# A change to a kernel

A Trainium2 kernel in raw Bass for eight cores. Each change is traced through the code before it is run; then its result is given, and at the end why.

## The inputs

From the reference program:

~~~python
D_MODEL = 1024
BATCH = 1
SEQ = 2048
DEPTH = 1
CONV_WIDTH = D_MODEL
CONV_K = 3
MLA_HEADS = 8
QK_NOPE = 128
QK_ROPE = 64
V_HEAD = 128
Q_LORA = 384
KV_LORA = 256
MLA_WIDTH = MLA_HEADS * V_HEAD
ROPE_THETA = 10000.0
Q_BLOCK = 128
EPS = 1e-6
_SEGMENTS = [CONV_WIDTH, CONV_WIDTH, CONV_WIDTH, CONV_WIDTH,
             Q_LORA, KV_LORA, QK_ROPE, MLA_WIDTH,
             D_MODEL, D_MODEL]
N_IN = int(sum(_SEGMENTS))
SPLIT_POINTS = [int(v) for v in np.cumsum(_SEGMENTS)[:-1]]
kernel_name = "hybrid_conv_mla_gated_merge"
_drawn_inputs = setup_inputs
def setup_inputs(seed: int = 0) -> dict:
    key = jax.random.key(seed)
    ks = jax.random.split(key, 20)
    f32 = jnp.float32
    def w(k, shape, fan_in):
        return jax.random.normal(k, shape, f32) * (fan_in ** -0.5)
    def gain(k, shape):
        return 1.0 + 0.01 * jax.random.normal(k, shape, f32)
    x = jax.random.normal(ks[0], (BATCH, SEQ, D_MODEL), f32)
    c = jax.random.normal(ks[1], (BATCH, D_MODEL), f32)
    positions = jnp.broadcast_to(jnp.arange(SEQ, dtype=jnp.int32)[None, :], (BATCH, SEQ))
    return {
        "x": x,
        "c": c,
        "positions": positions,
        "w_ada": w(ks[2], (DEPTH, D_MODEL, 3 * D_MODEL), D_MODEL) * 0.1,
        "b_ada": 0.01 * jax.random.normal(ks[3], (DEPTH, 3 * D_MODEL), f32),
        "g_pre": gain(ks[4], (DEPTH, D_MODEL)),
        "w_in": w(ks[5], (DEPTH, D_MODEL, N_IN), D_MODEL),
        "conv_w": w(ks[6], (DEPTH, CONV_K, CONV_WIDTH), CONV_K),
        "w_conv_out": w(ks[7], (DEPTH, CONV_WIDTH, D_MODEL), CONV_WIDTH),
        "g_q": gain(ks[8], (DEPTH, Q_LORA)),
        "w_uq": w(ks[9], (DEPTH, Q_LORA, MLA_HEADS * (QK_NOPE + QK_ROPE)), Q_LORA),
        "g_kv": gain(ks[10], (DEPTH, KV_LORA)),
        "w_ukv": w(ks[11], (DEPTH, KV_LORA, MLA_HEADS * (QK_NOPE + V_HEAD)), KV_LORA),
        "w_mla_out": w(ks[12], (DEPTH, MLA_WIDTH, D_MODEL), MLA_WIDTH),
        "w_out": w(ks[13], (DEPTH, D_MODEL, D_MODEL), D_MODEL),
        "g_post": gain(ks[14], (DEPTH, D_MODEL)),
    }
def setup_inputs(seed=0):
    import zlib
    import numpy as np
    out = dict(_drawn_inputs(seed))
    spreads = {}
    factors = {'b_ada': 5.474,
     'g_pre': 8.0,
     'g_q': 22.993,
     'w_uq': 6.15,
     'g_kv': 24.445,
     'w_ukv': 3.416,
     'w_mla_out': 3.444,
     'g_post': 64.0}
    for name, (base, spread) in spreads.items():
        noise = np.random.default_rng([zlib.crc32(name.encode()), seed]).standard_normal(out[name].shape)
        drawn = base * np.exp(spread * noise) if base else spread * noise
        out[name] = __import__('jax').numpy.asarray(drawn.astype(out[name].dtype))
    for name, factor in factors.items():
        out[name] = (out[name] * factor).astype(out[name].dtype)
    return out
~~~

## The kernel

This version passes the check below. Parts that the changes do not touch are left out, as marked.

~~~python
from contextlib import ExitStack
import numpy as np
import concourse.bass as bass
from concourse import mybir
CORES = 8
P = 128
SEQ, D = 2048, 1024
KD = D // P
SB = SEQ // P
RUN = P // CORES
OWN = SB * RUN
TB = OWN // P
CONV_K = 3
PAD = CONV_K - 1
HALO = SB * PAD
EXT = OWN + HALO
EXT_AT = [*range(0, EXT - P, P), EXT - P]
HEADS, NOPE, ROPE, VD = 8, 128, 64, 128
HALF = ROPE // 2
Q_LORA, KV_LORA = 384, 256
KQ, KL = Q_LORA // P, KV_LORA // P
KVW = KV_LORA + ROPE
EPS = 1e-6
ROPE_THETA = 10000.0
SCALE = float((NOPE + ROPE) ** -0.5)
MASKED = -3.0e38
CH = 512
# ... lines 28 to 31 left out
ACT = mybir.ActivationFunctionType
ALU = mybir.AluOpType
AX = mybir.AxisListType
C_BADA = 0
C_GPRE = C_BADA + 3 * KD
C_GQ = C_GPRE + KD
C_CONV = C_GQ + KQ
C_GPOST = C_CONV + CONV_K * KD
C_ROW = C_GPOST + KD
N_CST = C_ROW + 1
ROUND = 12582912.0
def _parts(x, bits, n):
    out = []
    for _ in range(n - 1):
        e = np.floor(np.log2(x))
        step = 2.0 ** (e - bits + 1)
        p = np.floor(x / step) * step
        out.append(float(p))
        x = x - p
    return out + [float(np.float32(x))]
TWO_PI = _parts(2.0 * np.pi, 8, 5)
TURN_STEPS = 2 + 2 * len(TWO_PI)
TAB_STEPS = 2 + 2 * TURN_STEPS + 1
TABLE = SB + TB
RAW = 4
RING, RING_F = 3, 5
RING_START = 6
START = RING + RING_START
AHEAD = 2
UNITS = []
TILES = []
FIRST = KQ + 4
H_GROUPS = [(0, 2), (2, 3), (3, 4), (4, 5), (5, 6), (6, 7), (7, 8)]
H_POOL = 7
BY_POOL = (2, 4)
START_LOW = {3: 0, 6: 1, 7: 2, 10: 3, 11: 4, 12: 5, 14: 6}
START_ROOT = 1
R_AT = 128
ADA_RAW = 7
START_LOADS = [("ada", 0), ("ada", 1), ("ada", 2), ("ada", 3), ("w1", 0), ("ada", 4), ("ada", 5), ("w1", 1), ("ada", 6),
               ("ada", 7), ("w1", 2), ("ada", 8), ("ada", 9), ("w1", 3), ("ada", 10), ("ada", 11), ("w1", 4), ("w1", 5),
               ("ada", 12), ("ada", 13), ("w1", 6), ("ada", 14), ("ada", 15), ("w1", 7), ("w1", 8)]
START_PRODUCTS = [(n, k) for n in range(3) for k in range(4)] + [(n, 4) for n in range(3)] + [(3, k) for k in range(5)] \
    + [(n, 5) for n in range(4)] + [(4, k) for k in range(6)] + [(5, k) for k in range(6)] + [(n, 6) for n in range(6)] \
    + [(6, k) for k in range(7)] + [(n, 7) for n in range(FIRST)]
EXTRA = {}
W_TILES = []
def _unit(kind, i, tile=None):
    if tile is not None and tile not in W_TILES:
        W_TILES.append(tile)
        TILES.append(tile)
    UNITS.append((kind, i, W_TILES.index(tile) if tile is not None else None))
def _plan():
    w1 = 0
    for j in range(KQ):
        _unit("qlat", j, ("w1", w1))
        w1 += 1
    for i in range(KD):
        for kind in "vcbz":
            _unit(kind, i, ("w1", w1))
            w1 += 1
            if (kind, i) == ("c", 1):
                _unit("qss", 0)
            if kind == "z" and i >= 1:
                TILES.append(("stat", 2 * (i - 1)))
                TILES.append(("stat", 2 * (i - 1) + 1))
    for kind in ("ga", "ya", "zz", "gb"):
        for j in range(KD):
            _unit(kind, j, ("w1", w1))
            w1 += 1
            if kind == "ga":
                TILES.append(("gate", j))
            if kind == "ya" and j < 2:
                TILES.append(("stat", SB - 2 + j))
            if kind == "ya" and j in (5, 6):
                _unit("gg", j - 5)
            if kind == "ga" and j in (1, 4, 7):
                _unit("kvb", j // 3)
    def keys(g):
        for a in (KL, *range(KL)):
            _unit("kt", (g, a))
    def queries(kind, half):
        for tb in range(TB):
            _unit(kind, (tb, half), ("qr", half) if kind == "qr" else None)
    for b in range(SB):
        _unit("kv", b, ("xt", b))
        if 4 <= b < SB - 1:
            EXTRA[len(UNITS) - 1] = [(b // 4 - 1, b % 4)]
        if b in (7, 11, 15):
            keys((b - 7) // 4)
        if b in (3, 7, 11, 15):
            for h in (b // 2 - 1, b // 2):
                _unit("q", h, ("uq", h // 2))
        if b in (6, 9):
            queries("qr", b // 8)
        if b in (8, 12):
            queries("qrt", b // 12)
    EXTRA[UNITS.index(("kv", SB - 1, W_TILES.index(("xt", SB - 1))))] = [(SB // 4 - 1, 0), (SB // 4 - 1, 1)]
    EXTRA[len(UNITS) - 1] = [(SB // 4 - 1, 2)]
    half = HEADS // 2
    for a, heads in ((0, range(half)), (0, range(half, HEADS)), (1, range(half, HEADS)), (1, range(half))):
        for h in heads:
            _unit("qt", (h, a), ("uk", h // 4))
        if (a, heads[0]) == (0, 0):
            keys(3)
_plan()
KW_BEHIND = [("w1", 20 + 4 * part) for part in range(KL + 1)]
LAST_GATE = [t for t in W_TILES if t[0] == "w1"][-1]
W_FINAL = len(W_TILES)
for _t in [("uv", i) for i in range(2)] + [("mo", i) for i in range(KD)] + [("wo", i) for i in range(KD)]:
    W_TILES.append(_t)
    TILES.append(_t)
UNIT_AT = {(kind, i): n for n, (kind, i, _) in enumerate(UNITS)}
TILE_AT = {t: s for s, t in enumerate(TILES)}
W_AT = {t: j for j, t in enumerate(W_TILES)}
LAST_USE = {}
for _n, (_, _, _j) in enumerate(UNITS):
    if _j is not None:
        LAST_USE[_j] = _n
N_UNITS = len(UNITS)
ROTARY = {}
for _kind, _i, _ in UNITS:
    if _kind == "qr":
        ROTARY[_i] = len(ROTARY)
def tile_width(t):
    kind = t[0]
    if kind in ("uq", "qr"):
        return 2 * Q_LORA
    return 1024
def latent_columns(i):
    n = ROPE if i == KL else P
    return slice(i * P, i * P + n), slice(i * D, i * D + KD * n), n
OL_PAIRS = [[], [0], [1], [2, 3]]
OL_EARLY = SB - 2
F_EARLY = 2
A_UNITS = [[0, 1, 2, 3], [4, 5], [6, 7]] + [[b] for b in range(8, SB)]
EXP_AHEAD = 2
CHUNKS, GROUPS = [], []
for _blocks in A_UNITS:
    _ch, _keys, _off = [], [], 0
    for _b in _blocks:
        for _c in range(_b // 4 + 1):
            _w = min(CH, (_b + 1) * P - _c * CH)
            _ch.append((_b, _c, len(_ch), _off + _c * CH, _w))
        _keys += [(_b, j, _off + j * P) for j in range(_b + 1)]
        _off += (_b + 1) * P
    CHUNKS.append(_ch)
    GROUPS.append([_keys[i:i + 4] for i in range(0, len(_keys), 4)])
CHUNK_N, BANK_USE = {}, {}
_uses = [0] * 4
# ... lines 182 to 186 left out
SCORE_USES = list(_uses)
SEGMENTS = {}
BLOCK_END = {}
# ... lines 190 to 195 left out
GROUP_N = {}
# ... lines 197 to 199 left out
GROUP_END = [max(s for (u, i, _), s in SEGMENTS.items() if GROUP_N[u, i] == n) for n in range(len(GROUP_N))]
def attention_steps():
    steps = [("scores", -1, i) for i in range(len(CHUNKS[0]))]
    late = []
    for u in range(len(A_UNITS)):
# ... lines 205 to 207 left out
        for i in range(max(len(GROUPS[u]) + 1, n_s)):
            if i < n_s:
                steps.append(("scores", u, i))
            if i < len(GROUPS[u]):
                steps.append(("turn", u, i))
# ... lines 213 to 221 left out
STEPS = attention_steps()
TURNS = {s[0:1] + s[1:]: n for n, s in enumerate(x for x in STEPS if x[0] in ("turn", "out"))}
P_LAST = {}
for _s, _n in TURNS.items():
    if _s[0] == "turn":
        P_LAST[_s[1]] = max(P_LAST.get(_s[1], 0), _n)
def build(nc, xo, xtok, pos, cst, crow, gkv, invf, hmask, wada, xall, xt, w1, kvw, uq, qr, uk, uv, mo, wo, out):
    with ExitStack() as ctx:
        sem = lambda name: ctx.enter_context(nc.semaphore(name))
        sems = lambda name, n: [sem(f"{name}{i}") for i in range(n)]
        psum = ctx.enter_context(nc.psum_tensor("psum", [P, 8, CH], F32))
        base = (nc.sbuf_base + 63) // 64 * 64
        def at(name, kib, shape, dt=F32):
            return nc.alloc_sbuf_tensor_at(name, [P] + list(shape), dt, offset=base + int(kib * 1024))
        ones = at("ones", 0, [P])
        ident = at("ident", 0.5, [P])
        ident_b = at("ident_b", 1, [P], BF16)
        mask_b = at("mask_b", 1.25, [P], BF16)
        consts = at("consts", 1.5, [N_CST])
        ada = at("ada", 1.8125, [3 * KD])
        a_col = at("a_col", 1.90625, [KD])
        g_col = at("g_col", 1.9375, [KD])
        scale_b = at("scale_b", 2.78125, [KD])
        x_ss = at("x_ss", 1.96875, [SB])
        r_tok = at("r_tok", 2.03125, [SB])
        st_t = at("st_t", 2.09375, [3, SB])
# ... lines 248 to 263 left out
        R = 13.5625
# ... lines 265 to 332 left out
        diag = at("diag", R + 76, [KD, P])
# ... lines 334 to 366 left out
        m_a_d = nc.dram_tensor("m_a_d", (P, KD, OWN), F32)
        zgate_d = nc.dram_tensor("zgate_d", (P, KD, OWN), F32)
        gate_b_d = nc.dram_tensor("gate_b_d", (P, KD, OWN), F32)
# ... lines 370 to 393 left out
        gate_done = sem("gate_done")
# ... lines 395 to 403 left out
        diag_ready = sem("diag_ready")
        stat_done = sem("stat_done")
        st_step = sem("st_step")
        st_root = sem("st_root")
# ... lines 408 to 460 left out
        def bank(n):
            return psum[:, n % 8, :]
        def wait_free(eng, n):
            eng.wait_ge(p_free[n % 8], n // 8 + 1)
        def free(ins, n):
            ins.then_inc(p_free[n % 8], 1)
        def unit(*key):
            return UNIT_AT[key]
        def w_split(j):
            if RING <= j < START:
                return start_hi[j - RING], start_lo[j - RING]
            if j < W_FINAL:
                slot = j if j < RING else (j - RING_START) % RING
                return w_hi[:, slot, :], w_lo[:, slot, :]
            f = j - W_FINAL
            return f_hi[:, f % RING_F, :], f_lo[:, f % RING_F, :]
# ... lines 477 to 491 left out
        def tile_in(eng, t):
            if t[0] == "ada":
                eng.wait_ge(ada_in[t[1] % ADA_RAW], 16 * (t[1] // ADA_RAW + 1))
                return ada_raw[t[1] % ADA_RAW][:]
            s = TILE_AT[t]
            eng.wait_ge(raw_in[s % RAW], 16 * (s // RAW + 1))
            return raw[:, s % RAW, 0:tile_width(t)]
        def stop_at(n):
            for m in range(n, -1, -1):
                if UNITS[m][2] is not None:
                    j = min(UNITS[m][2] + AHEAD, W_FINAL - 1)
                    if n < FIRST:
                        j = START + min(n, 1)
                    return TILE_AT[W_TILES[j]]
        ACT_UNITS = {}
        for n, (kind, i, _) in enumerate(UNITS):
# ... lines 508 to 510 left out
        def _(sp):
            def load_ada(i):
                if i >= ADA_RAW:
                    before = i - ADA_RAW
                    by_pool = sum(m <= before for m in BY_POOL)
                    if before in BY_POOL:
                        sp.wait_ge(prod_ready, by_pool)
                    else:
                        sp.wait_ge(ada_done, before + 1 - by_pool)
                sp.dma_start(ada_raw[i % ADA_RAW][:], wada[i]).then_inc(ada_in[i % ADA_RAW], 16)
            source = {"gate": wada, "stat": xall, "w1": w1, "xt": xt, "uq": uq, "qr": qr,
                      "uk": uk, "uv": uv, "mo": mo, "wo": wo}
            def load(s):
                kind, i = t = TILES[s]
                if s >= RAW:
                    before = TILES[s - RAW]
                    if before[0] == "gate":
                        sp.wait_ge(gate_done, before[1] + 1)
                    elif before[0] == "stat":
                        sp.wait_ge(stat_done, before[1] + 1)
                    else:
                        sp.wait_ge(wlo, W_AT[before] + 1)
                n = {"gate": 2 * KD + i}.get(kind, i)
                sp.dma_start(raw[:, s % RAW, 0:tile_width(t)], source[kind][n]).then_inc(raw_in[s % RAW], 16)
            sp.dma_start(consts[:], cst).then_inc(cst_in, 16)
            sp.dma_start(h_f[:], xo).then_inc(xo_in, 16)
            sp.dma_start(c_row[:], crow.to_broadcast([P, D])).then_inc(crow_in, 16)
# ... lines 538 to 546 left out
            for s, t in enumerate(TILES):
# ... lines 548 to 555 left out
                if t == LAST_GATE:
                    for j in range(KD):
                        wait_free(sp, unit("ya", j))
                        wait_free(sp, unit("zz", j))
                    sp.dma_start(m_a_d.ap(), m_a[:]).then_inc(ma_out, 16)
                    sp.dma_start(zgate_d.ap(), zgate[:]).then_inc(zg_out, 16)
                if t == ("xt", 4):
                    for j in range(KD):
                        wait_free(sp, unit("gb", j))
                    sp.dma_start(gate_b_d.ap(), gate_b[:]).then_inc(gb_out, 16)
                if t == ("mo", 0):
# ... lines 567 to 584 left out
        def subtract(eng, out_, x, hi):
            return eng.tensor_tensor(out_, x, hi.bitcast(F32), ALU.subtract)
        def latents(heads, late):
            blocks = slice(OL_EARLY, SB) if late else slice(0, OL_EARLY)
            cols = slice(blocks.start * RUN, blocks.stop * RUN)
            return (o_lat[:, :, heads, blocks].rearrange("p a h b r -> p a h (b r)"),
                    ol_hi[:, :, heads, cols], ol_lo[:, :, heads, cols])
        def latents_low(eng, heads, part, signal):
            x, hi, lo = latents(heads, part == HEADS // 2)
            eng.wait_ge(ol_hi_r, part + 1)
            subtract(eng, lo, x, hi).then_inc(signal, 1)
        def two_heads(pair):
            return slice(2 * pair, 2 * pair + 2)
        @blk.gpsimd
        def _(pool):
            pool.memset(ones[:], 1.0).then_inc(ready, 1)
            pool.memset(ident[:], 0.0).then_inc(ready, 1)
            pool.memset(ident_b[:], 0.0).then_inc(ready, 1)
            pool.wait_ge(ready, 3)
# ... lines 604 to 656 left out
            def product_of(m):
                x = tile_in(pool, ("ada", BY_POOL[m]))
                if m >= 1:
                    pool.wait_ge(ada_act, m)
                pool.tensor_tensor(product[:], x, c_row[:], ALU.mult).then_inc(prod_ready, 1)
            def h_low(k):
                pool.wait_ge(hhi_ready, k + 1)
                subtract(pool, h_lo[:, k, :], h_f[:, k, :], h_hi[:, k, :]).then_inc(hlo_p, 1)
# ... lines 665 to 676 left out
        def _(act):
# ... lines 678 to 682 left out
            def prepare(t):
                kind, i = t
                if kind == "stat":
                    x = tile_in(act, t)
                    if i >= 1:
                        act.wait_ge(stat_done, i)
                    act.activation(junk_a[:], x, ACT.Square, accum_out=x_ss[:, i:i + 1]).then_inc(stat_done, 1)
                elif t in W_AT:
                    j = W_AT[t]
                    x = tile_in(act, t)
                    w_buffer_free(act, j)
                    act.activation(w_split(j)[0][:, 0:tile_width(t)], x, ACT.Copy).then_inc(whi, 1)
            def product_sum(m):
                act.wait_ge(prod_ready, m + 1)
                column = BY_POOL[m] // 2 + KD * (BY_POOL[m] % 2)
                act.activation(product[:], product[:], ACT.Copy, accum_out=ada[:, column:column + 1]).then_inc(ada_act, 1)
            def h_block(k):
                g = [g for g, (first, end) in enumerate(H_GROUPS) if first <= k < end][0]
                act.wait_ge(col_step, 2 * g + 3)
                act.wait_ge(xr_ready, 1 + k // (KD // 2))
                for dst in (h_hi, h_f):
                    ins = act.activation(dst[:, k, :], h_f[:, k, :], ACT.Identity, bias=ada[:, k:k + 1],
                                         scale=a_col[:, k:k + 1])
                ins.then_inc(hhi_ready, 1)
            act.wait_ge(ro_step, 1)
            act.activation(r_o[:, 1, :], r_o[:, 0, :], ACT.Sqrt).then_inc(ro_root, 1)
            product_sum(0)
            prepare(W_TILES[0])
# ... lines 711 to 724 left out
            def y_high(i):
                act.wait_ge(y_ready, i + 1)
                act.activation(y_hi[:, i, :], y_t[:, i % 2, :], ACT.Copy).then_inc(yhi_r, 1)
            def key_extra(g, s):
                if s == 1:
                    act.wait_ge(lt_step, 5 * g + 1)
                    act.activation(kv_t[:, 1, 4 * g:4 * g + 4], kv_t[:, 0, 4 * g:4 * g + 4], ACT.Sqrt).then_inc(lt_root, 1)
                if s == 2:
                    four = slice(4 * (g % 2), 4 * (g % 2) + 4)
                    act.wait_ge(lat_n, 4 * g + 4)
                    act.activation(kn_hi[:, 4 * g:4 * g + 4, :], lat[:, four, 0:KV_LORA], ACT.Copy).then_inc(kn_hi_r, 1)
            place = START
            for n, (kind, i, _) in enumerate(UNITS):
                while place <= stop_at(n - 1 if n == unit("kv", SB - 1) else n):
                    prepare(TILES[place])
                    place += 1
                if kind == "qlat":
# ... lines 742 to 744 left out
                elif kind == "v":
                    if i == 2:
                        act.wait_ge(qs_step, 1)
                        act.activation(r_q[:, 1, :], r_q[:, 0, :], ACT.Sqrt).then_inc(qs_root, 1)
                    act.wait_ge(p_full, n + 1)
                    if i >= 2:
                        wait_free(act, unit("c", i - 2))
                    act.activation(v_t[:, i % 2, 0:OWN], bank(n)[:, 0:OWN], ACT.Copy).then_inc(u_act, 1)
                    if i == 3:
                        for k in range(KQ):
                            act.wait_ge(qn_f, k + 1)
                            act.activation(qn_hi[:, k, :], q_lat[:, k, :], ACT.Copy).then_inc(qn_hi_r, 1)
                elif kind == "c" and i == KD - 1:
                    act.wait_ge(tab_step, TAB_STEPS)
                    act.activation(s_half[:], ang[:], ACT.Sin, scale=0.5).then_inc(tab_sin, 1)
                    act.activation(sin_t[:], ang[:], ACT.Sin).then_inc(tab_sin, 1)
                elif kind == "b" and i >= 1:
                    y_high(i - 1)
                elif kind in ("z", "zz"):
                    act.wait_ge(p_full, n + 1)
                    if kind == "zz" and i < 2:
                        wait_free(act, unit("z", KD - 2 + i))
                    elif i >= 2:
                        wait_free(act, unit(kind, i - 2))
                    if kind == "z" and i >= 2:
                        act.wait_ge(y_ready, i - 1)
                    act.activation(sg_t[:, i % 2, :], bank(n)[:, 0:OWN], ACT.Sigmoid).then_inc(u_act, 1)
                elif kind in ("ga", "gb"):
                    if kind == "ga" and i == 2:
                        y_high(KD - 1)
                    act.wait_ge(p_full, n + 1)
                    dst = gate_a if kind == "ga" else gate_b
                    free(act.activation(dst[:, i, :], bank(n)[:, 0:OWN], ACT.Sigmoid), n)
                elif kind == "gg":
                    act.wait_ge(p_full, n + 1)
                    free(act.activation(gg[:, i * CH:(i + 1) * CH], bank(n), ACT.Copy), n)
                elif kind == "kvb":
                    cols, _, width = latent_columns(i)
                    act.wait_ge(p_full, n + 1)
                    free(act.activation(kv_bias[:, cols], bank(n)[:, 0:width], ACT.Copy), n)
                elif kind == "kv":
                    if i == 0:
                        act.wait_ge(st_step, 1)
                        act.activation(st_t[:, 1, :], st_t[:, 0, :], ACT.Sqrt).then_inc(st_root, 1)
                    wait_free(act, n)
                    if i >= 1:
                        act.wait_ge(lat_sq, i)
                    act.activation(junk_l[:], lat[:, i % 8, 0:KV_LORA], ACT.Square,
                                   accum_out=kv_ss[:, i:i + 1]).then_inc(lat_sq, 1)
                elif kind == "kt":
                    g, a = i
                    cols = slice(g * CH, (g + 1) * CH)
                    dst = kT_hi[:, a, cols] if a < KL else kr_hi[:, cols]
                    act.wait_ge(p_full, n + 1)
                    act.activation(dst, bank(n), ACT.Copy).then_inc(u_act, 1)
                elif kind == "q":
                    act.wait_ge(p_full, n + 1)
                    act.wait_ge(zg_out, 16)
                    act.wait_ge(ma_out, 16)
                    act.activation(qd_hi[:, i, :], bank(n)[:, 0:OWN], ACT.Copy).then_inc(u_act, 1)
                elif kind == "qrt":
                    tb, half = i
                    act.wait_ge(p_full, n + 1)
                    act.wait_ge(gb_out, 16)
                    dst = qr_s[:, 8 * tb:8 * tb + 8, 4 * half:4 * half + 4, :].rearrange("p b h r -> p h b r")
                    src = bank(n).rearrange("p (h b r) -> p h b r", h=4, b=8)
                    for h in range(4):
                        ins = act.activation(dst[:, h], src[:, h], ACT.Copy)
                    ins.then_inc(u_act, 1)
                elif kind == "qt":
# ... lines 815 to 818 left out
                    act.activation(qt_hi[:, a, :, h, :], bank(n)[:, 0:OWN].rearrange("p (b r) -> p b r", r=RUN),
                                   ACT.Copy).then_inc(u_act, 1)
                if n - 2 >= 0 and UNITS[n - 2][0] == "kvb":
                    part = UNITS[n - 2][1]
                    cols, part_i, _ = latent_columns(part)
# ... lines 824 to 828 left out
            def exponentials(u, first, end):
                for b, c, s_bank, off, w in CHUNKS[u][first:end]:
                    if c == 0:
                        act.wait_ge(nm_ready, b + 1)
                    if off == 0 and u >= 2:
                        act.wait_ge(t_full, P_LAST[u - 2] + 1)
                    act.activation(probs[:, u % 2, off:off + w], psum[:, s_bank, 0:w], ACT.Exp,
                                   bias=neg_max[:, b:b + 1], scale=SCALE,
                                   accum_out=row_sum[:, b, c:c + 1]).then_inc(s_free[s_bank], 1)
# ... lines 838 to 885 left out
            for tb in range(TB):
# ... lines 887 to 892 left out
                act.wait_ge(o_step, 6 * tb + 2)
                act.activation(o_t[:, tb, 1:2], o_t[:, tb, 0:1], ACT.Sqrt).then_inc(o_root, 1)
        @blk.vector
        def _(dve):
            def newton(r, root, mean, step, done):
                dve.reciprocal(r, root).then_inc(step, 1)
                dve.wait_ge(step, done + 1)
                dve.scalar_tensor_tensor(out=root, in0=r, scalar=-0.5, in1=r, op0=ALU.mult, op1=ALU.mult).then_inc(step, 1)
                dve.wait_ge(step, done + 2)
                dve.tensor_tensor(root, root, mean, ALU.mult).then_inc(step, 1)
                dve.wait_ge(step, done + 3)
                dve.scalar_tensor_tensor(out=r, in0=root, scalar=1.5, in1=r, op0=ALU.add, op1=ALU.mult).then_inc(step, 1)
                dve.wait_ge(step, done + 4)
            dve.wait_ge(ready, 6)
            dve.wait_ge(cst_in, 16)
            dve.tensor_scalar(mask_b[:], iota_f[:], consts[:, C_ROW:C_ROW + 1], MASKED, ALU.is_gt, ALU.mult).then_inc(ready, 1)
            def modulation(t, column, done):
                x = tile_in(dve, t)
                if done >= 1:
                    dve.wait_ge(ada_done if t[0] == "ada" else gate_done, done)
                dve.scalar_tensor_tensor(out=junk[:], in0=x, scalar=1.0, in1=c_row[:], op0=ALU.mult, op1=ALU.mult,
                                         accum_out=ada[:, column:column + 1])\
                   .then_inc(ada_done if t[0] == "ada" else gate_done, 1)
            def prepare(t):
                kind, i = t
                if kind == "gate":
                    modulation(t, 2 * KD + i, i)
                elif t in W_AT:
                    j = W_AT[t]
                    cols = slice(0, tile_width(t))
                    hi, lo = w_split(j)
                    dve.wait_ge(whi, j + 1)
                    subtract(dve, lo[:, cols], raw[:, TILE_AT[t] % RAW, cols], hi[:, cols]).then_inc(wlo, 1)
            dve.tensor_scalar(scale_b[:], consts[:, C_BADA + KD:C_BADA + 2 * KD], 1.0, None, ALU.add).then_inc(col_step, 1)
            dve.wait_ge(col_step, 1)
            summed = [0]
            for half in range(2):
                dve.wait_ge(sq_ready, half + 1)
                dve.tensor_reduce(sq_sum[:, half, :],
                                  squares[:, half * KD // 2:(half + 1) * KD // 2, :].rearrange("p k n -> p n k"),
                                  AX.X, ALU.add).then_inc(sqs_ready, 1)
            dve.wait_ge(sqs_ready, 2)
            dve.tensor_tensor(sq_sum[:, 0, :], sq_sum[:, 0, :], sq_sum[:, 1, :], ALU.add).then_inc(sqs_ready, 1)
            def h_columns(g):
                first, end = H_GROUPS[g]
                last = 2 * end - 1
                dve.wait_ge(ada_done, last + 1 - sum(i <= last for i in BY_POOL))
                if sum(i <= last for i in BY_POOL):
                    dve.wait_ge(ada_act, sum(i <= last for i in BY_POOL))
                m = slice(first, end)
                dve.tensor_tensor(ada[:, m], ada[:, m], consts[:, C_BADA + first:C_BADA + end], ALU.add)
                dve.tensor_tensor(a_col[:, m], ada[:, KD + first:KD + end], scale_b[:, m], ALU.add).then_inc(col_step, 1)
                dve.wait_ge(col_step, 2 * g + 2)
                dve.tensor_tensor(a_col[:, m], a_col[:, m], consts[:, C_GPRE + first:C_GPRE + end], ALU.mult).then_inc(col_step, 1)
            def normed(half):
                dve.wait_ge(rb_ready, 1)
                rows = slice(half * KD // 2, (half + 1) * KD // 2)
                dve.tensor_tensor(h_f[:, rows, :], h_f[:, rows, :],
                                  psum[:, 7, R_AT:R_AT + EXT].unsqueeze(1).to_broadcast([P, KD // 2, EXT]),
                                  ALU.mult).then_inc(xr_ready, 1)
            def h_low(m):
                dve.wait_ge(hhi_ready, m + 1)
                subtract(dve, h_lo[:, m, :], h_f[:, m, :], h_hi[:, m, :]).then_inc(hlo_d, 1)
            dve.wait_ge(crow_in, 16)
            for i in range(2 * KD):
                if i not in BY_POOL:
                    modulation(("ada", i), i // 2 + KD * (i % 2), summed[0])
                    summed[0] += 1
                if i == 0:
                    dve.wait_ge(ss_ready, 1)
                    dve.tensor_scalar(r_o[:, 0, :], psum[:, 7, 0:len(EXT_AT)], 1.0 / D, EPS, ALU.mult, ALU.add).then_inc(ro_step, 1)
                    dve.wait_ge(ro_root, 1)
                    newton(r_o[:, 2, :], r_o[:, 1, :], r_o[:, 0, :], ro_step, 1)
                    for b in range(len(EXT_AT)):
                        ins = dve.tensor_scalar(r_diag[:, b, :], ident[:], r_o[:, 2, b:b + 1], None, ALU.mult)
                    ins.then_inc(ro_step, 1)
                if i == START_ROOT:
                    normed(0)
                for g in range(len(H_GROUPS)):
                    if i == 2 * H_GROUPS[g][1] - (2 if 2 * H_GROUPS[g][1] - 1 in BY_POOL else 1):
                        h_columns(g)
                if i == KD - 1:
                    normed(1)
                if i in START_LOW:
                    prepare(W_TILES[START_LOW[i]])
            h_low(KD - 1)
            for j in range(FIRST, START):
                prepare(W_TILES[j])
            def y_low(i):
                dve.wait_ge(yhi_r, i + 1)
                subtract(dve, y_lo[:, i, :], y_t[:, i % 2, :], y_hi[:, i, :]).then_inc(ylo_r, 1)
            def key_extra(g, s):
                blocks = slice(4 * g, 4 * g + 4)
                four = slice(4 * (g % 2), 4 * (g % 2) + 4)
                if s == 0:
                    dve.wait_ge(lat_sq, 4 * g + 4)
                    dve.tensor_scalar(kv_t[:, 0, blocks], kv_ss[:, blocks], 1.0 / KV_LORA, EPS, ALU.mult, ALU.add).then_inc(lt_step, 1)
                if s == 1:
                    dve.wait_ge(lt_root, g + 1)
                    newton(kv_t[:, 2, blocks], kv_t[:, 1, blocks], kv_t[:, 0, blocks], lt_step, 5 * g + 1)
                    for b in range(4):
                        x = lat[:, 4 * (g % 2) + b, 0:KV_LORA]
                        dve.scalar_tensor_tensor(out=x, in0=x, scalar=kv_t[:, 2, 4 * g + b:4 * g + b + 1],
                                                 in1=gkv_row[:], op0=ALU.mult, op1=ALU.mult).then_inc(lat_n, 1)
                if s == (3 if g < SB // 4 - 2 else 2):
                    dve.wait_ge(kn_hi_r, g + 1)
                    subtract(dve, kn_lo[:, 4 * g:4 * g + 4, :], lat[:, four, 0:KV_LORA],
                             kn_hi[:, 4 * g:4 * g + 4, :]).then_inc(kn_lo_r, 1)
            place = START
            for n, (kind, i, _) in enumerate(UNITS):
                while place <= stop_at(n - 1 if n == unit("kv", SB - 1) else n):
                    prepare(TILES[place])
                    place += 1
                x = bank(n)[:, 0:OWN]
                if kind == "v":
                    if i == 6:
                        for k in range(KD):
                            ins = dve.tensor_scalar(b_bc[:, k, :], ones[:], ada[:, k:k + 1], None, ALU.mult)
                        ins.then_inc(bb_ready, 1)
                    if i == 2:
                        dve.wait_ge(qs_root, 1)
                        newton(q_sq[:, 0, :], r_q[:, 1, :], r_q[:, 0, :], qs_step, 1)
                        for k in range(KQ):
                            dve.scalar_tensor_tensor(out=q_lat[:, k, :], in0=q_lat[:, k, :],
                                                     scalar=consts[:, C_GQ + k:C_GQ + k + 1], in1=q_sq[:, 0, :],
                                                     op0=ALU.mult, op1=ALU.mult).then_inc(qn_f, 1)
                    if i == 4:
# ... lines 1020 to 1026 left out
                elif kind == "c":
# ... lines 1028 to 1037 left out
                    for tap in range(CONV_K):
                        col = C_CONV + tap * KD + i
                        w_tap, u = consts[:, col:col + 1], u_t[:, i % 2, :, tap:tap + RUN]
                        if tap == 0:
                            dve.tensor_scalar(cv, u, w_tap, None, ALU.mult).then_inc(cv_step, 1)
                        else:
                            dve.wait_ge(cv_step, 3 * i + tap)
                            dve.scalar_tensor_tensor(out=cv, in0=u, scalar=w_tap, in1=cv, op0=ALU.mult,
                                                     op1=ALU.add).then_inc(cv_step, 1)
                elif kind == "b":
                    dve.wait_ge(p_full, n + 1)
                    dve.wait_ge(cv_step, 3 * i + 3)
                    free(dve.tensor_tensor(cv_t[:, i % 2, :], x, cv_t[:, i % 2, :], ALU.mult), n)
                    if i >= 1:
                        y_low(i - 1)
                elif kind == "z":
                    dve.wait_ge(u_act, ACT_UNITS[n])
                    if i >= 2:
                        dve.wait_ge(ylo_r, i - 1)
                    free(dve.tensor_tensor(y_t[:, i % 2, :], x, sg_t[:, i % 2, :], ALU.mult), n)
                    wait_free(dve, n)
                    wait_free(dve, unit("b", i))
                    dve.tensor_tensor(y_t[:, i % 2, :], y_t[:, i % 2, :], cv_t[:, i % 2, :], ALU.mult).then_inc(y_ready, 1)
                    if i == KD - 1:
                        dve.wait_ge(y_ready, KD)
                elif kind == "ga" and i == 3:
                    y_low(KD - 1)
                elif kind == "ga" and i == 1:
                    dve.wait_ge(tab_sin, 2)
                    dve.scalar_tensor_tensor(out=cos_t[:], in0=s_half[:], scalar=-2.0, in1=s_half[:],
                                             op0=ALU.mult, op1=ALU.mult).then_inc(tab_sin, 1)
                    dve.wait_ge(tab_sin, 3)
                    dve.tensor_scalar(cos_t[:], cos_t[:], 1.0, None, ALU.add).then_inc(tab_sin, 1)
                    dve.wait_ge(tab_sin, 4)
                elif kind == "ya":
                    if i == 3:
                        dve.wait_ge(gate_done, KD)
                        dve.tensor_tensor(g_col[:], ada[:, 2 * KD:], consts[:, C_BADA + 2 * KD:C_BADA + 3 * KD],
                                          ALU.add).then_inc(diag_ready, 1)
                        dve.wait_ge(diag_ready, 1)
                        dve.tensor_tensor(g_col[:], g_col[:], consts[:, C_GPOST:C_GPOST + KD], ALU.mult).then_inc(diag_ready, 1)
                        dve.wait_ge(diag_ready, 2)
                        for k in range(KD):
                            ins = dve.tensor_scalar(diag[:, k, :], ident[:], g_col[:, k:k + 1], None, ALU.mult)
                        ins.then_inc(diag_ready, 1)
                    dve.wait_ge(p_full, n + 1)
                    wait_free(dve, unit("ga", i))
                    free(dve.tensor_tensor(m_a[:, i, :], x, gate_a[:, i, :], ALU.mult), n)
                elif kind == "zz":
                    dve.wait_ge(u_act, ACT_UNITS[n])
                    free(dve.tensor_tensor(zgate[:, i, :], x, sg_t[:, i % 2, :], ALU.mult), n)
                elif kind == "kvb":
                    _, part_i, width = latent_columns(i)
                    dve.wait_ge(p_full, n + 1)
                    for k in range(KD):
                        cols = kw_raw[:, part_i][:, k * width:(k + 1) * width]
                        ins = dve.tensor_scalar(cols, cols, a_col[:, k:k + 1], None, ALU.mult)
                    ins.then_inc(kw_scaled, 1)
                elif kind == "gb" and i == 6:
                    dve.wait_ge(stat_done, SB)
                    dve.tensor_scalar(st_t[:, 0, :], x_ss[:], 1.0 / D, EPS, ALU.mult, ALU.add).then_inc(st_step, 1)
                elif kind == "qss":
                    dve.wait_ge(p_full, n + 1)
                    free(dve.tensor_scalar(r_q[:, 0, :], x, 1.0 / Q_LORA, EPS, ALU.mult, ALU.add), n)
                    wait_free(dve, n)
                    dve.sem_inc(qs_step, 1)
                elif kind == "kv":
                    if i == 0:
                        dve.wait_ge(st_root, 1)
                        newton(r_tok[:], st_t[:, 1, :], st_t[:, 0, :], st_step, 1)
                        for j in range(KL + 1):
                            wait_free(dve, unit("kvb", j))
                        wait_free(dve, unit("zz", KD - 1))
                    if i >= 8 and i % 4 == 0:
                        dve.wait_ge(kn_lo_r, i // 4 - 1)
                        dve.wait_ge(kr_step, i // 4 - 1)
                    dve.wait_ge(p_full, n + 1)
                    free(dve.scalar_tensor_tensor(out=lat[:, i % 8, :], in0=bank(n)[:, 0:KVW], scalar=r_tok[:, i:i + 1],
                                                  in1=kv_bias[:], op0=ALU.mult, op1=ALU.add), n)
                elif kind == "kt":
                    g, a = i
                    cols = slice(g * CH, (g + 1) * CH)
                    hi, lo = (kT_hi[:, a, cols], kT_lo[:, a, cols]) if a < KL else (kr_hi[:, cols], kr_lo[:, cols])
                    dve.wait_ge(u_act, ACT_UNITS[n])
                    free(subtract(dve, lo, bank(n), hi), n)
                elif kind == "q":
                    dve.wait_ge(u_act, ACT_UNITS[n])
                    free(subtract(dve, qd_lo[:, i, :], x, qd_hi[:, i, :]), n)
                elif kind == "qr":
                    tb, half = i
                    q1 = x.rearrange("p (h d) -> p h d", h=4)[:, :, 0:HALF]
                    q2 = x.rearrange("p (h d) -> p h d", h=4)[:, :, HALF:ROPE]
                    c, s_ = (t[:, SB + tb, :].unsqueeze(1).to_broadcast([P, 4, HALF]) for t in (cos_t, sin_t))
                    dve.wait_ge(p_full, n + 1)
# ... lines 1132 to 1139 left out
                    for d in range(2):
                        dve.tensor_tensor(q_rope[tb][:, :, d * ROPE:d * ROPE + HALF], rt[:, 0], rt[:, 1], ALU.subtract)
                        ins = dve.tensor_tensor(q_rope[tb][:, :, d * ROPE + HALF:(d + 1) * ROPE], rt[:, 2], rt[:, 3], ALU.add)
                    ins.then_inc(rotated, 1)
                elif kind == "qrt":
                    tb, half = i
                    dve.wait_ge(u_act, ACT_UNITS[n])
                    rows = slice(ROPE, P)
                    src = bank(n).rearrange("p (h b r) -> p h b r", h=4, b=8)
                    dst = qr_s[:, 8 * tb:8 * tb + 8, 4 * half:4 * half + 4, :].rearrange("p b h r -> p h b r")
                    for h in range(4):
                        ins = subtract(dve, dst[rows, h], src[rows, h], dst[rows, h])
                    free(ins, n)
                elif kind == "qt":
# ... lines 1154 to 1159 left out
                    free(subtract(dve, qt_lo[:, a, :, h, :], x.rearrange("p (b r) -> p b r", r=RUN), qt_hi[:, a, :, h, :]), n)
                if n >= 3 and UNITS[n - 3][0] == "kvb":
                    part_n = UNITS[n - 3][1]
                    cols, part_i, _ = latent_columns(part_n)
# ... lines 1164 to 1169 left out
            def row_maximum(u, i):
# ... lines 1171 to 1178 left out
                if c > 0:
# ... lines 1180 to 1182 left out
                    dve.wait_ge(mx_step, maxima[0])
                dve.tensor_scalar(neg_max[:, b:b + 1], most, -SCALE, None, ALU.mult).then_inc(nm_ready, 1)
            def normalise(b):
                for c in range(b // 4 + 1):
                    s_bank, use = BANK_USE[b, c]
                    dve.wait_ge(s_free[s_bank], use + 1)
                dve.tensor_reduce(total[:, b:b + 1], row_sum[:, b, 0:b // 4 + 1], AX.X, ALU.add).then_inc(iv_step, 1)
                dve.wait_ge(iv_step, 2 * b + 1)
                dve.reciprocal(inverse[:, b:b + 1], total[:, b:b + 1]).then_inc(iv_step, 1)
                dve.wait_ge(iv_step, 2 * b + 2)
                dve.wait_ge(pv_done, BLOCK_END[b] + 1)
                if b >= 4:
                    dve.wait_ge(t_full, [k for s, k in TURNS.items() if s[0] == "out" and s[2] == b - 4][0] + 1)
                dve.tensor_scalar(o_n[:, b % 4, :], psum[:, 6 + b % 2, 0:KV_LORA], inverse[:, b:b + 1], None,
                                  ALU.mult).then_inc(acc_free, 1)
# ... lines 1198 to 1212 left out
            def gated_low(h):
                dve.wait_ge(og_hi_r, h + 1)
                subtract(dve, o_lo[:, h, :], o_g[:, h, :], o_hi[:, h, :]).then_inc(og_lo_r, 1)
            def gated(h):
                dve.wait_ge(f_full, h + 1)
                if h == 0:
                    dve.wait_ge(zg_in, 16)
                dve.tensor_tensor(o_g[:, h, :], psum[:, h % 4, 0:OWN], zgate2[:, h, :], ALU.mult).then_inc(f_free[h % 4], 1)
# ... lines 1221 to 1232 left out
            def merged_low(n):
                dve.wait_ge(m_hi_r, n + 1)
                subtract(dve, m_lo[:, n, :], m_a2[:, n, :], m_hi[:, n, :]).then_inc(m_lo_r, 1)
            for n in range(KD):
# ... lines 1237 to 1242 left out
                dve.wait_ge(f_free[4 + n % 4], n // 4 + 1)
                dve.tensor_tensor(m_a2[:, n, :], m_a2[:, n, :], e_t[:, n, :], ALU.add).then_inc(m_ready, 1)
                if n >= 1:
                    merged_low(n - 1)
# ... lines 1247 to 1250 left out
            for tb in range(TB):
                st = lambda n: o_t[:, tb, n:n + 1]
                def gained(f):
                    half = slice(f * CH, (f + 1) * CH)
                    dve.wait_ge(o_sq_r, 2 * tb + f + 1)
                    dve.tensor_tensor(o_fin[:, tb, half], psum[:, 2 * tb + f, :], gg[:, half], ALU.mult).then_inc(o_gained, 1)
                dve.wait_ge(o_sq_r, 2 * tb + 1)
                dve.tensor_scalar(st(0), o_ss[:, tb, 0:1], 1.0 / D, EPS, ALU.mult, ALU.add).then_inc(o_step, 1)
                gained(0)
                dve.wait_ge(o_sq_r, 2 * tb + 2)
                dve.wait_ge(o_step, 6 * tb + 1)
                dve.scalar_tensor_tensor(out=st(0), in0=o_ss[:, tb, 1:2], scalar=1.0 / D, in1=st(0), op0=ALU.mult,
                                         op1=ALU.add).then_inc(o_step, 1)
                gained(1)
                dve.wait_ge(o_root, tb + 1)
                newton(st(2), st(1), st(0), o_step, 6 * tb + 2)
                dve.wait_ge(o_gained, 2 * tb + 2)
                for f in range(2):
                    half = slice(f * CH, (f + 1) * CH)
                    dve.scalar_tensor_tensor(out=o_fin[:, tb, half], in0=o_fin[:, tb, half], scalar=st(2),
                                             in1=x_own[:, tb, half], op0=ALU.mult, op1=ALU.add).then_inc(o_done, 1)
        @blk.tensor
        def _(pe):
            def passes(out_, a, b, start, stop):
                pe.matmul(out_, a[0], b[1], start=start, stop=False)
                pe.matmul(out_, a[1], b[0], start=False, stop=False)
                return pe.matmul(out_, a[0], b[0], start=False, stop=stop)
# ... lines 1278 to 1289 left out
            def split_ready(j):
                pe.wait_ge(wlo, j + 1)
            def columns(pair, k, n=P):
                return tuple(x[:, k * n:(k + 1) * n] for x in pair)
# ... lines 1294 to 1305 left out
            for n, (kind, i, j) in enumerate(UNITS):
# ... lines 1307 to 1328 left out
                elif kind == "gg":
                    pe.wait_ge(diag_ready, 3)
                    for k in range(4):
                        ins = pe.matmul(o[:, k * P:(k + 1) * P], ones[:], diag[:, 4 * i + k, :], start=True, stop=True,
# ... lines 1333 to 1471 left out
def kernel(x, c, positions, w_ada, b_ada, g_pre, w_in, conv_w, w_conv_out, g_q, w_uq, g_kv, w_ukv,
# ... lines 1473 to 1477 left out
    def cols(v, n):
        return _np.ascontiguousarray(v.reshape(n, P).T)
    def tiles(w):
        k, n = w.shape
        return w.reshape(k // P, P, n // P, P).transpose(2, 1, 0, 3).reshape(n // P, P, k)
# ... lines 1483 to 1534 left out
    for name, a in maps[0].items():
        args[name] = nc.dram_tensor(f"in_{name}", a.shape, _mybir.dt.from_np(a.dtype), kind="ExternalInput").ap()
    out = nc.dram_tensor("out", (TB, P, D), F32, kind="ExternalOutput").ap()
# ... lines 1538 to 1542 left out
~~~

## The check

Each version is built for the chip and then run in the instruction-level simulator with its race detector on. The run must end, and the outputs must be finite and agree with the reference within bounds. A version can fail by a data race, a semaphore race, a deadlock, NaN or inf, wrong values, a read of memory that it has not written, or a refusal by the build. The simulator fills memory that was never written with NaN and refuses most reads of bytes that still belong to an earlier tile.

## Change 1, to the kernel above

~~~diff
--- before.py
+++ after.py
@@ -81,6 +81,7 @@
         W_TILES.append(tile)
         TILES.append(tile)
     UNITS.append((kind, i, W_TILES.index(tile) if tile is not None else None))
+SPREAD = [("gate", _n) for _n in range(KD)] + [("stat", _n) for _n in range(KD, 3 * SB // 4)]
 def _plan():
     w1 = 0
     for j in range(KQ):
@@ -93,17 +94,16 @@
             if (kind, i) == ("c", 1):
                 _unit("qss", 0)
             if kind == "z" and i >= 1:
-                TILES.append(("stat", 2 * (i - 1)))
-                TILES.append(("stat", 2 * (i - 1) + 1))
+                TILES.append(("stat", i - 1))
+            if (kind, i) == ("b", KD - 1):
+                TILES.append(("stat", KD - 1))
     for kind in ("ga", "ya", "zz", "gb"):
         for j in range(KD):
             _unit(kind, j, ("w1", w1))
             w1 += 1
-            if kind == "ga":
-                TILES.append(("gate", j))
-            if kind == "ya" and j < 2:
-                TILES.append(("stat", SB - 2 + j))
-            if kind == "ya" and j in (5, 6):
+            if j in (1, 4, 7):
+                TILES.append(SPREAD.pop(0))
+            if kind == "gb" and j in (5, 6):
                 _unit("gg", j - 5)
             if kind == "ga" and j in (1, 4, 7):
                 _unit("kvb", j // 3)
@@ -115,6 +115,8 @@
             _unit(kind, (tb, half), ("qr", half) if kind == "qr" else None)
     for b in range(SB):
         _unit("kv", b, ("xt", b))
+        if b < SB // 4:
+            TILES.append(("stat", 3 * SB // 4 + b))
         if 4 <= b < SB - 1:
             EXTRA[len(UNITS) - 1] = [(b // 4 - 1, b % 4)]
         if b in (7, 11, 15):
@@ -149,6 +151,7 @@
     if _j is not None:
         LAST_USE[_j] = _n
 N_UNITS = len(UNITS)
+STAT_ROWS = [slice(0, 3 * SB // 4), slice(3 * SB // 4, SB)]
 ROTARY = {}
 for _kind, _i, _ in UNITS:
     if _kind == "qr":
@@ -783,9 +786,11 @@
                     act.wait_ge(p_full, n + 1)
                     free(act.activation(kv_bias[:, cols], bank(n)[:, 0:width], ACT.Copy), n)
                 elif kind == "kv":
-                    if i == 0:
-                        act.wait_ge(st_step, 1)
-                        act.activation(st_t[:, 1, :], st_t[:, 0, :], ACT.Sqrt).then_inc(st_root, 1)
+                    if i in (0, 11):
+                        g = i // 11
+                        rows = STAT_ROWS[g]
+                        act.wait_ge(st_step, 5 * g + 1)
+                        act.activation(st_t[:, 1, rows], st_t[:, 0, rows], ACT.Sqrt).then_inc(st_root, 1)
                     wait_free(act, n)
                     if i >= 1:
                         act.wait_ge(lat_sq, i)
@@ -981,6 +986,10 @@
             def y_low(i):
                 dve.wait_ge(yhi_r, i + 1)
                 subtract(dve, y_lo[:, i, :], y_t[:, i % 2, :], y_hi[:, i, :]).then_inc(ylo_r, 1)
+            def row_means(g):
+                rows = STAT_ROWS[g]
+                dve.wait_ge(stat_done, rows.stop)
+                dve.tensor_scalar(st_t[:, 0, rows], x_ss[:, rows], 1.0 / D, EPS, ALU.mult, ALU.add).then_inc(st_step, 1)
             def key_extra(g, s):
                 blocks = slice(4 * g, 4 * g + 4)
                 four = slice(4 * (g % 2), 4 * (g % 2) + 4)
@@ -1069,17 +1078,17 @@
                     dve.wait_ge(tab_sin, 3)
                     dve.tensor_scalar(cos_t[:], cos_t[:], 1.0, None, ALU.add).then_inc(tab_sin, 1)
                     dve.wait_ge(tab_sin, 4)
+                elif kind == "gb" and i == 3:
+                    dve.wait_ge(gate_done, KD)
+                    dve.tensor_tensor(g_col[:], ada[:, 2 * KD:], consts[:, C_BADA + 2 * KD:C_BADA + 3 * KD],
+                                      ALU.add).then_inc(diag_ready, 1)
+                    dve.wait_ge(diag_ready, 1)
+                    dve.tensor_tensor(g_col[:], g_col[:], consts[:, C_GPOST:C_GPOST + KD], ALU.mult).then_inc(diag_ready, 1)
+                    dve.wait_ge(diag_ready, 2)
+                    for k in range(KD):
+                        ins = dve.tensor_scalar(diag[:, k, :], ident[:], g_col[:, k:k + 1], None, ALU.mult)
+                    ins.then_inc(diag_ready, 1)
                 elif kind == "ya":
-                    if i == 3:
-                        dve.wait_ge(gate_done, KD)
-                        dve.tensor_tensor(g_col[:], ada[:, 2 * KD:], consts[:, C_BADA + 2 * KD:C_BADA + 3 * KD],
-                                          ALU.add).then_inc(diag_ready, 1)
-                        dve.wait_ge(diag_ready, 1)
-                        dve.tensor_tensor(g_col[:], g_col[:], consts[:, C_GPOST:C_GPOST + KD], ALU.mult).then_inc(diag_ready, 1)
-                        dve.wait_ge(diag_ready, 2)
-                        for k in range(KD):
-                            ins = dve.tensor_scalar(diag[:, k, :], ident[:], g_col[:, k:k + 1], None, ALU.mult)
-                        ins.then_inc(diag_ready, 1)
                     dve.wait_ge(p_full, n + 1)
                     wait_free(dve, unit("ga", i))
                     free(dve.tensor_tensor(m_a[:, i, :], x, gate_a[:, i, :], ALU.mult), n)
@@ -1094,17 +1103,21 @@
                         ins = dve.tensor_scalar(cols, cols, a_col[:, k:k + 1], None, ALU.mult)
                     ins.then_inc(kw_scaled, 1)
                 elif kind == "gb" and i == 6:
-                    dve.wait_ge(stat_done, SB)
-                    dve.tensor_scalar(st_t[:, 0, :], x_ss[:], 1.0 / D, EPS, ALU.mult, ALU.add).then_inc(st_step, 1)
+                    row_means(0)
                 elif kind == "qss":
                     dve.wait_ge(p_full, n + 1)
                     free(dve.tensor_scalar(r_q[:, 0, :], x, 1.0 / Q_LORA, EPS, ALU.mult, ALU.add), n)
                     wait_free(dve, n)
                     dve.sem_inc(qs_step, 1)
                 elif kind == "kv":
+                    if i == 10:
+                        row_means(1)
+                    if i in (0, 12):
+                        g = i // 12
+                        rows = STAT_ROWS[g]
+                        dve.wait_ge(st_root, g + 1)
+                        newton(r_tok[:, rows], st_t[:, 1, rows], st_t[:, 0, rows], st_step, 5 * g + 1)
                     if i == 0:
-                        dve.wait_ge(st_root, 1)
-                        newton(r_tok[:], st_t[:, 1, :], st_t[:, 0, :], st_step, 1)
                         for j in range(KL + 1):
                             wait_free(dve, unit("kvb", j))
                         wait_free(dve, unit("zz", KD - 1))
~~~

### Trace

1. The diff, hunk by hunk.
- `SPREAD` is a new list: gates 0 to 7, then stats 8 to 11.
- `_plan`, conv loop: one stat per `z` instead of two, plus `("stat", KD - 1)` after `("b", KD - 1)`. This touches `TILES`, the raw ring slots (`s % RAW`), `raw_in` and `stat_done`.
- `_plan`, gate loop: a pop from `SPREAD` at j in 1, 4, 7 of all four kinds; the `gg` units move from `ya` to `gb`. This touches `TILES`, `UNITS` and the PSUM banks.
- `_plan`, kv loop: stats 12 to 15 after `xt` 0 to 3.
- `STAT_ROWS`: rows 0:12 and 12:16.
- ScalarE `kv`: a root at i = 0 and i = 11, on `st_step` and `st_root`.
- VectorE: `row_means`; the `diag` block moves from `ya` 3 to `gb` 3; `row_means(0)` at `gb` 6, `row_means(1)` at `kv` 10; newton at `kv` 0 and 12.

2. Stat coverage. The conv loop gives `z` i = 1..7 the stats 0..6, and the `b` line gives stat 7. `SPREAD` holds 8 + 4 = 12 entries (`range(KD, 3 * SB // 4)` is 8..11), and the pops number 4 kinds times 3, so 12; the list neither underflows nor keeps a leftover. The kv loop adds 12..15. All 16 stats appear once, and all 8 gates appear once. Set membership is right; order is the next question.

3. Order of the conv part of `TILES`. The inner loop is `for kind in "vcbz":`, so for each i the order is v, c, b, z.
- i = 1: w1 tiles for v, c, b, z, then `("stat", 0)`.
- i = 4: the tile for z, then `("stat", 3)`.
- i = 6: the tile for z, then `("stat", 5)`.
- i = 7: the tiles for v, c, b; then the new line `if (kind, i) == ("b", KD - 1): TILES.append(("stat", KD - 1))` appends `("stat", 7)`; then the tile for z; then `TILES.append(("stat", i - 1))` appends `("stat", 6)`.
So the sequence is ..., stat 5, v7, c7, b7, stat 7, z7, stat 6. Stat 7 stands before stat 6. Does any consumer need ascending order?

4. The ScalarE consumer. `prepare` has `if i >= 1: act.wait_ge(stat_done, i)`, then `act.activation(junk_a[:], x, ACT.Square, accum_out=x_ss[:, i:i + 1]).then_inc(stat_done, 1)`. The tiles are taken in `TILES` order by `while place <= stop_at(...)`: `prepare(TILES[place])`, `place += 1`. By hand: stat 0 has no wait and brings `stat_done` to 1; stat 3 waits for 3 and brings it to 4; stat 5 waits for 5 and brings it to 6. The next stat tile is stat 7: it waits for `stat_done` >= 7 while the value is 6. The increment that would make it 7 belongs to stat 6, two places later on the same ScalarE queue.

5. Could another engine supply that seventh increment? The printed uses of `stat_done` elsewhere are waits: `sp.wait_ge(stat_done, before[1] + 1)` in `load`, and `dve.wait_ge(stat_done, rows.stop)` in `row_means`. VectorE's `prepare` handles `gate` and the weight tiles only. The total is 16 stats against a wait of 16 in `row_means(1)`, which leaves no room for an extra increment in a program whose sum of sixteen columns is waited for exactly. The Trainium skill's page on PSUM says that ScalarE's queue is strict FIFO, so stat 6 cannot overtake the blocked wait. ScalarE stops for ever at stat 7.

6. Is that point reached? `stop_at(n)` gives the position in `TILES` of the weight tile two ahead of unit n (`AHEAD = 2`). For `("c", 7)` the tile two ahead is z7, which lies past stat 7, so `prepare(("stat", 7))` is issued before that unit's own ScalarE work. Loading stat 7 is not the obstacle: it reuses the slot of the tile four earlier, stat 5, whose `stat_done` of 6 is reached. The hang follows whatever the timing.

7. What stalls behind it. VectorE's weight subtract waits on `whi`, raised only by ScalarE's `prepare`; z7 never gets its high part, so `wlo` stops and TensorE waits in `split_ready`. SP, when it reloads the slot of stat 7, waits for `stat_done` 8. Every queue ends behind ScalarE.

8. The remaining places, taken as if the order were ascending. Gates: `ga` takes 0, 1, 2, `ya` 3, 4, 5, `zz` 6 at j = 1 and 7 at j = 4, then stat 8; `gb` takes stats 9, 10, 11. `modulation` waits `gate_done` >= i, and gates do ascend. The moved `diag` block waits `gate_done` >= 8 at `gb` 3; gate 7 follows the zz 4 tile, far enough ahead to be prepared. `gg` follows `gb` 5 and `gb` 6, after the `gb` 3 block, so `diag_ready` 3 is earlier on VectorE.

9. Step counts. `row_means(0)` makes `st_step` 1; newton adds four, to 5; `row_means(1)` makes 6, which is ScalarE's `5 * 1 + 1` at `kv` 11. The second newton starts with `done` = 6 and waits 7 to 10, matching its increments. `st_root` goes 1, 2, and VectorE waits for `g + 1`. Rows 0:12 of `r_tok` serve `kv` 0..11, and rows 12:16 are made at `kv` 12 before their first read. These close.

10. Late stats write `junk_a` and read raw slots at kv time. Where `junk_a` lies is in left-out lines, so overlap with later buffers is not judged; it would come after the hang in any case.

11. Weighing. The swapped order of stats 7 and 6 makes ScalarE wait for its own later increment on every schedule, and it is met during the conv units, before any of the later moved code. No earlier fault shows in the printed lines. The forecast is a deadlock.

Verdict before the run: it deadlocks (chance of passing: 2 in 100).

### Result

The version deadlocked.

~~~text
DeadlockException: Deadlock detected!
simulate(): machine quiescent with 43 timeline(s) still parked — deadlock:
  core 0 I-2098: parked on SemWait { wait: SyncWait { sync_type: semaphore, id: 147, ant_name: Some("whi"), wait_mode: sem_ge_imm, wait_value: Some(35), wait_reg: None }, receive_overhead_ns: 7 }
  core 0 I-307: parked on SemWait { wait: SyncWait { sync_type: semaphore, id: 144, ant_name: Some("stat_done"), wait_mode: sem_ge_imm, wait_value: Some(8), wait_reg: None }, receive_overhead_ns: 0 }
  core 0 I-4130: parked on SemWait { wait: SyncWait { sync_type: semaphore, id: 148, ant_name: Some("wlo"), wait_mode: sem_ge_imm, wait_value: Some(35), wait_reg: None }, receive_overhead_ns: 29 }
~~~

## Trying a fix

Steps 3 to 7 found this: `stat` 7 precedes 6. The printed parks, three of 43, match: `whi` 35 is VectorE's wait for w1 tile 34 (z7), `wlo` 35 TensorE's for it, `stat_done` 8 SP's slot reload. Appending 7 after z7's own `stat` 6 restores order.

~~~diff
--- before.py
+++ after.py
@@ -96,5 +96,5 @@
             if kind == "z" and i >= 1:
                 TILES.append(("stat", i - 1))
-            if (kind, i) == ("b", KD - 1):
+            if (kind, i) == ("z", KD - 1):
                 TILES.append(("stat", KD - 1))
     for kind in ("ga", "ya", "zz", "gb"):
~~~

The order becomes z7, stat 6, stat 7, ga0, so every `act.wait_ge(stat_done, i)` follows its increment. Two adjacent stats after z7 are what the passing kernel had, and the count stays 16. Steps 8 and 9 then apply as traced. The remaining risk is memory reuse in left-out lines: the later `diag` block, gates that read `c_row` during `zz`, and stats that write `junk_a` beside `kv`. A race there would have been hidden by the hang. Chance of passing: 73 in 100.

The patched version passed the check.

The run confirms that stat 7 behind stat 6 ends the hang, and its race detector found nothing in the buffers whose placing the forecast left open; it was not run on a chip. The patch cures the fault. It gives up part of the spreading: stats 6 and 7 stand side by side after z7, instead of one on each side of it. The gates and the later stats already ascend, so no other place in `TILES` needs mending.

## Why change 1 failed

ScalarE's `prepare` puts `if i >= 1: act.wait_ge(stat_done, i)` in front of the `activation` that increments `stat_done`, so the stat tiles must stand in `TILES` in ascending order. The rule that decides is the Trainium skill's, on its PSUM page: ScalarE's queue is strict FIFO. Before the change, stats `2 * (i - 1)` and `2 * (i - 1) + 1` were appended in order. A chip would hang too, since the wait has no other printed source (not run).

The trace in hindsight. The forecast was right, and for the true cause. Steps 3, 4 and 6 decided it and hold: step 6 recounts as entry 32 + 2 = 34 of `W_TILES`. ScalarE's own wait for `stat_done` 7 is not among the three parks shown; those three are waits behind it, and the patched run, which changes only where stat 7 stands, bears the cause out.

Step 5 says that the sum "is waited for exactly", but `dve.wait_ge(stat_done, rows.stop)` asks for at least 16, so that count alone excludes no extra increment. The printed uses of `stat_done` carry the step, and the result bears it out. Step 7's "Every queue ends behind ScalarE" is wider than its evidence: GpSimd's queue is partly left out, and the message shows only three of 43 parked timelines. Step 10's doubt about `junk_a` rested on left-out lines; the simulator's pass of the patched version met no fault there.

To carry over. When a change reorders a list that drives an in-order queue, write out the new order and check that the increments which a counted wait needs from that same queue come from earlier entries, especially where two appends sit at different points of one loop's last trip.
